# A change to a kernel

A Trainium2 kernel in raw Bass. Each change is traced through the code before it is run; then its result is given, and at the end why.

## The inputs

From the reference program:

~~~python
D_MODEL = 2048
BATCH = 1
SEQ = 256
DEPTH = 1
MIX_WIDTH = D_MODEL
GROUP_WIDTH = MIX_WIDTH // 4
HEAD_DIM = 128
N_HEADS_PER_MIXER = GROUP_WIDTH // HEAD_DIM
CHUNK = 128
SHORT_CONV = 3
CONFORMER_CONV = 31
POOL_WINDOWS = (2, 4, 8, 16)
POOL_GROUP = GROUP_WIDTH // len(POOL_WINDOWS)
D_FF = ((8 * D_MODEL // 3 + 255) // 256) * 256
PLE_DIM = 256
EPS = 1e-6
A_COLS = 2 * GROUP_WIDTH
B_COLS = 3 * GROUP_WIDTH
C_COLS = 2 * GROUP_WIDTH
D_COLS = GROUP_WIDTH
IN_COLS = A_COLS + B_COLS + C_COLS + D_COLS
N_MIXERS = 4
N_SWA = (DEPTH + 3) // N_MIXERS
N_RWKV = (DEPTH + 2) // N_MIXERS
N_MLSTM = (DEPTH + 1) // N_MIXERS
N_FOX = DEPTH // N_MIXERS
SWA_HEAD_DIM = 64
SWA_HEADS = D_MODEL // SWA_HEAD_DIM
SWA_KV_HEADS = SWA_HEADS // 8
SWA_GROUP = SWA_HEADS // SWA_KV_HEADS
SWA_WIDTH = SWA_HEADS * SWA_HEAD_DIM
SWA_KV_WIDTH = SWA_KV_HEADS * SWA_HEAD_DIM
SWA_IN = 2 * SWA_WIDTH + 2 * SWA_KV_WIDTH
SWA_WINDOW = 128
SWA_BLOCK = 128
REL_BUCKETS = 32
RWKV_N_MIX = 6
def setup_inputs(seed=0):
    out = dict(first_inputs(seed))
    for name, value in second_inputs(seed + 1).items():
        if name != "x":
            out[name + "_2"] = value
    return out
def setup_inputs(seed=0):
    import zlib
    import numpy as np
    out = dict(_drawn_inputs(seed))
    spreads = {}
    factors = {'sgu_ln_g': 5.931,
     'sgu_ln_b': 8.0,
     'sgu_b': 4.144,
     'cf_conv_b': 4.358,
     'cf_ln_g': 3.477,
     'cf_ln_b': 8.0,
     'norm_ple_g': 7.846,
     'rel_bias_2': 2.821,
     'swa_norm_2': 4.48,
     'swa_q_gain_2': 8.0,
     'swa_k_gain_2': 8.0,
     'swa_sinks_2': 32.509}
    for name, (base, spread) in spreads.items():
        noise = np.random.default_rng([zlib.crc32(name.encode()), seed]).standard_normal(out[name].shape)
        drawn = base * np.exp(spread * noise) if base else spread * noise
        out[name] = __import__('jax').numpy.asarray(drawn.astype(out[name].dtype))
    for name, factor in factors.items():
        out[name] = (out[name] * factor).astype(out[name].dtype)
    return out
~~~

## The kernel

This version passes the check below. Parts that the changes do not touch are left out, as marked.

~~~python
import numpy as np
from contextlib import ExitStack
import concourse.bass as bass
import concourse.mybir as mybir
F32 = mybir.dt.float32
F32R = mybir.dt.float32r
ALU = mybir.AluOpType
ACT = mybir.ActivationFunctionType
AX = mybir.AxisListType.X
P = 128
D = 2048
S = 256
T = S // P
CW = 512
NG = D // CW
KT = D // P
CK = 2
EPS = 1e-6
RAW = 8
SPL = 4
TAPS = 31
WINDOWS = (2, 4, 8, 16)
HD = 64
HG = 8
# ... lines 25 to 43 left out
START = [sum(n for n, _ in UNITS[:u]) for u in range(len(UNITS) + 1)]
# ... lines 45 to 59 left out
H_PV = {}
for _g in range(4):
    for _r in range(3):
        H_PV[_g, _r] = len(HALVES)
        HALVES += "a"
T_FFN, T_HID, T_PLE, T_SWA, T_K, T_OG = 0, 4, 15, 19, 22, 23
def low_count(n):
# ... lines 67 to 82 stand in the diff
        self.oct, self.a, self.d, self.h, self.turns = oct, a, d, h, turns
    @classmethod
    def at(cls, r, j=0):
        return cls(12 * r + 2 * j, 4 * r + j, 8 * r + j, 0, 4 * r + j)
ONCE = Lap()
# ... lines 88 to 102 left out
def build(nc, x, p, norm_mix_g, w_in, sgu_ln_g, sgu_ln_b, sgu_w, sgu_b, sc_conv_w, cf_conv_w,
# ... lines 104 to 108 left out
    win_v, wout_v, wg_v, wu_v, wd_v = map(rows, (w_in, w_out, w_gate, w_up, w_down))
    wpg_v, wpp_v, swi_v, swo_v = map(rows, (w_ple_gate, w_ple_proj, swa_w_in, swa_w_out))
    x_v = x.rearrange("b (t p) n -> p (b t) n", p=P)
# ... lines 112 to 118 stand in the diff
        def bank(name):
            return ctx.enter_context(nc.psum_tensor(name, [P, 512], F32))
        def sem(name):
            return ctx.enter_context(nc.semaphore(name))
        w_raw = sb("w_raw", [P, RAW, CK, CW])
        w_hi = sb("w_hi", [P, SPL, CK, CW], F32R)
        w_lo = sb("w_lo", [P, SPL, CK, CW], F32R)
# ... lines 126 to 132 stand in the diff
        wide = sb("wide", [P, T, D])
        big = sb("big", [P, D])
        tile = [sb(f"tile{i}", [P, 1024]) for i in range(8)]
        def tok(i):
            return tile[i][:].rearrange("p (t n) -> p t n", t=T)
        def feat(i):
            return tile[i][:].rearrange("p (k n) -> p k n", k=4)
# ... lines 140 to 143 left out
        gqk = sb("gqk", [P, 1])
# ... lines 145 to 150 left out
        ms = sb("ms", [P, 12, 16])
# ... lines 152 to 164 left out
        V_CB, V_LG, V_LB, V_SC, V_PS, V_SB, V_Q, V_K = 80, 84, 88, 92, 104, 108, 112, 113
        R_X, R_SGU, R_CONF, R_FFN, R_PLE, R_FIN, R_SWA, R_K, R_Q = range(9)
# ... lines 167 to 169 left out
        x_in = [sem(f"x_in{c}") for c in range(8)]
        mix_in = sem("mix_in")
        params_in = sem("params_in")
# ... lines 173 to 178 stand in the diff
        used = sem("used")
        left = {"a": sem("left_act"), "d": sem("left_dve")}
        tp_ready = sem("tp_ready")
# ... lines 182 to 201 left out
        q_squares = sem("q_squares")
        scores = sem("scores")
# ... lines 204 to 208 left out
        last_bank = sem("last_bank")
        last_sums = sem("last_sums")
        blocks_done = sem("blocks_done")
# ... lines 212 to 219 stand in the diff
        q_ready = sem("q_ready")
        blocks_out = sem("blocks_out")
        turned_hi = sem("turned_hi")
        turned_lo = sem("turned_lo")
        stored = sem("stored")
        def wait_left(eng, u, lap=ONCE):
# ... lines 226 to 228 left out
        def wait_unit(eng, u, lap=ONCE):
            eng.wait_ge(used, LAST_CHUNK[u] + 8 * lap.oct)
        def wait_low(eng, s, lap=ONCE):
            if s in POOL_LOW:
                eng.wait_ge(low_by_pool, POOL_LOW.index(s) + 1)
            else:
                eng.wait_ge(lo_ready, s + 1 - sum(1 for i in POOL_LOW if i < s) + 8 * lap.oct)
        def taker(h):
            return "a" if HALVES[h] == "a" else "d"
        def wait_half_left(eng, h, lap=ONCE):
            n = sum(1 for i in range(h + 1) if taker(i) == taker(h))
            eng.wait_ge(tp_left[taker(h)], n + (lap.h if taker(h) == "d" else 0))
        def wait_half(eng, h, lap=ONCE):
            eng.wait_ge(tp_ready, h + 1 + lap.h)
# ... lines 243 to 255 left out
        small_loads += [
# ... lines 257 to 259 left out
            (tile[0][V_Q:V_Q + 1, 0:HD], swa_q_gain), (tile[0][V_Q:V_Q + 1, HD:P], swa_q_gain),
            (tile[0][V_K:V_K + 1, 0:HD], swa_k_gain), (tile[0][V_K:V_K + 1, HD:P], swa_k_gain),
            (tile[1][0:TAPS * 4, 0:P], cf_conv_w.rearrange("l k (c p) -> (l k c) p", p=P)),
        ]
        other_loads = [
# ... lines 265 to 268 left out
            (big[:, 0:512], sgu_ln_g.rearrange("l h d -> l (h d)").partition_broadcast(P)),
            (big[:, 512:1024], sgu_ln_b.rearrange("l h d -> l (h d)").partition_broadcast(P)),
# ... lines 271 to 273 left out
        def turn_buffers(n):
# ... lines 275 to 277 left out
                i = 2 * ((n - T_PLE) % 2)
                return tile[2 + i][:], tile[3 + i][:]
            if n == T_K:
# ... lines 281 to 288 stand in the diff
        def quarters(dst):
            return dst.rearrange("p k (t q n) -> p k t q n", t=T, q=4)
        def conv_operands(lag, f):
            col = 4 * (TAPS - 1 - lag) + f
            return feat(0)[:, f, 0:S - lag], cw[:, col:col + 1], vec[:, V_CB + f:V_CB + f + 1]
        block = ctx.enter_context(nc.Block())
# ... lines 295 to 304 stand in the diff
                    sp_.wait_ge(turned_lo, low_count(freed))
                put(n, lap)
                fetch(n, lap)
            def put(n, lap=ONCE):
                sp_.wait_ge(blocks_done, n + 1 + lap.turns)
                sp_.dma_start(parked[:, :], turn_buffers(n)[0]).then_inc(blocks_out, 16)
            def from_quarters(dst, scratch, landed):
                blocks = scratch.rearrange("(q j) (r m) -> r j q m", q=4, r=4)
                for r in range(4):
                    sp_.dma_start(dst[32 * r:32 * (r + 1)].rearrange("p (q m) -> p q m", q=4), blocks[r]).then_inc(landed, 16)
            def fetch(n, lap=ONCE):
                sp_.wait_ge(blocks_out, 16 * (n + 1) + 16 * lap.turns)
# ... lines 317 to 332 stand in the diff
                load(c, win_v, CK * c, CW * IN_ORDER[0])
            for dst, src in small_loads:
                sp_.dma_start(dst, src).then_inc(params_in, 16)
            for u in range(1, 8):
                for c in range(8):
                    load(START[u] + c, win_v, CK * c, CW * IN_ORDER[u])
            for j in range(NG):
                load(START[PROJ_UNIT + j], wpp_v, 0, CW * j)
            for j in range(NG):
                for c in range(8):
                    load(START[OUT_UNIT + j] + c, wout_v, OUT_ROWS[c], CW * j)
                    if j >= 2 and c == 4:
                        move(T_FFN + j - 2)
            def load_pair(s, col, lap=ONCE, n=None):
                for c in range(8):
                    load(s + c, wg_v, CK * c, col, lap)
                for c in range(8):
                    load(s + 8 + c, wu_v, CK * c, col, lap)
                    if n is not None and c == 5:
                        move(n, lap)
            for n, (i, c) in enumerate(WOVEN):
                load(START[FFN_UNIT] + n, (wg_v, wu_v)[i], CK * c, 0)
                if n in (4, 12):
                    move(T_FFN + 2 + n // 8)
            with sp_.Fori(0, 2) as r:
                with sp_.Fori(0, 3) as j:
                    load_pair(START[FFN_UNIT + 2], (r * 4 + j) * CW + CW, Lap.at(r, j), T_HID)
                for n, (d, c) in enumerate(DOWN):
                    load(START[FFN_UNIT + 8] + n, wd_v, r * KT + CK * c, CW * d, Lap.at(r))
                    if n == 12:
                        move(T_HID + 3, Lap.at(r))
                load_pair(START[FFN_UNIT + 12], r * (4 * CW) + 4 * CW, Lap.at(r))
            base = FFN_UNIT + 26
            with sp_.Fori(0, 2) as j:
                load_pair(START[base], j * CW + 9 * CW, Lap(oct=2 * j, turns=j), T_HID + 8)
            for n, (d, c) in enumerate(TAIL):
                load(START[base + 4] + n, wd_v, 2 * KT + CK * c, CW * d)
# ... lines 370 to 373 left out
            for n, (j, c) in enumerate(DOWN):
                load(START[PLE_UNIT] + n, wpg_v, CK * c, CW * j)
# ... lines 376 to 383 left out
                if n == 28:
                    move(T_SWA + 1, freed=T_PLE + 3)
# ... lines 386 to 424 stand in the diff
                sp_.dma_start(out_v[:, :, CW * j:CW * (j + 1)], resid[:, :, CW * j:CW * (j + 1)]).then_inc(stored, 16)
            for t in range(T):
                sp_.wait_ge(last_sums, t + 1)
                sp_.dma_start(out_v[:, t, 3 * CW:], resid[:, t, 3 * CW:]).then_inc(stored, 16)
            sp_.wait_ge(stored, 16 * (NG - 1 + T))
        @block.gpsimd
        def _(pool):
# ... lines 432 to 440 left out
            for dst, src in other_loads:
                pool.dma_start(dst, src).then_inc(late_in, 16)
# ... lines 443 to 446 left out
            def rsqrt(k, src, n, scale):
                pool.wait_ge(want, k + 1)
                pool.tensor_scalar(eps_ms[:, k, 0:n], src, scale, EPS, ALU.mult, ALU.add).then_inc(eps_done, 1)
                pool.wait_ge(eps_done, k + 1)
                pool.tensor_tensor(rs[:, k, 0:n], eps_ms[:, k, 0:n], minus_half[:, 0:n], ALU.pow).then_inc(got, 1)
            rsqrt(R_X, ms[:, R_X, 0:T], T, 1.0 / D)
            pool.wait_ge(bias_sb, 1)
            pool.dma_start(bias_rows, tile[4][0:32, 512:896]).then_inc(bias_out, 16)
            rsqrt(R_SGU, mv[:, :, 1], 8, 1.0)
            rsqrt(R_CONF, cmv[:, :, 1], T, 1.0)
            pool.wait_ge(sgu_ready, 1)
            pool.dma_start(big[:, :], final_norm_g.rearrange("(l n) -> l n", l=1).partition_broadcast(P)).then_inc(bias_in, 16)
            for k in (R_FFN, R_PLE, R_FIN):
                rsqrt(k, ms[:, k, 0:T], T, 1.0 / D)
# ... lines 461 to 472 stand in the diff
            rsqrt(R_K, ms[:, R_K, 0:8], 8, 1.0 / HD)
            for g in range(4):
# ... lines 475 to 493 stand in the diff
                    s_ = scale if isinstance(scale, float) else scale[:, t:t + 1]
                    last = act.activation(dst[:, t], acc[u % 2][t][:], func, scale=s_)
                last.then_inc(left["a"], 1)
            def high(h, dst, gains=None, lap=ONCE, halves=2):
                for i in range(halves):
                    wait_half(act, h + i, lap)
                    if gains is None:
                        last = act.activation(dst[:, 2 * i:2 * i + 2], half_tile(h + i), ACT.Copy)
                    else:
                        for k in range(2):
                            last = act.activation(dst[:, 2 * i + k], half_tile(h + i)[:, k], ACT.Copy,
                                                  scale=gains[:, 2 * i + k:2 * i + k + 1])
                    last.then_inc(feat_hi, 1)
            def turned_high(n, dst, gains=None, lap=ONCE):
                act.wait_ge(turned, 64 * (n + 1) + 64 * lap.turns)
                src, dst = turned_tile(n), quarters(dst)
                if gains is None:
                    for t in range(T):
                        last = act.activation(dst[:, :, t], src[:, :, t], ACT.Copy)
                else:
                    for k in range(4):
                        last = act.activation(dst[:, k], src[:, k], ACT.Copy, scale=gains[:, k:k + 1])
# ... lines 516 to 522 left out
            def keys():
                act.wait_ge(turned, 64 * (T_K + 1))
                for t in range(T):
                    last = act.activation(quarters(feat(3))[:, :, t], turned_tile(T_K)[:, :, t], ACT.Copy)
                last.then_inc(turned_hi, 1)
            def copy(h, dst, scale=1.0):
                for i in range(2):
                    wait_half(act, h + i)
                    act.activation(dst[:, 512 * i:512 * (i + 1)], tp[(h + i) % 2][:], ACT.Copy,
                                   scale=scale).then_inc(tp_left["a"], 1)
# ... lines 533 to 542 left out
            for u in range(8):
                for c in range(8):
# ... lines 545 to 556 left out
                    if (u, c) == (1, 5):
                        wait_half(act, H_INIT + 1)
                        act.activation(hh[:, 12:14], half_tile(H_INIT + 1), ACT.Copy).then_inc(feat_hi, 1)
                        act.wait_ge(bias_psum, 1)
                        act.activation(tile[4][0:32, 512:896], sp[0][0:32, 0:384], ACT.Copy).then_inc(bias_sb, 1)
# ... lines 562 to 571 left out
                    if (u, c) == (6, 1):
                        wait_half_left(act, H_BG + 1)
                        act.activation(hh[:, 0:4], feat(5), ACT.Copy).then_inc(mix_hi, 1)
# ... lines 575 to 587 left out
            for j in range(NG):
                for c in range(8):
# ... lines 590 to 592 left out
                    if (j, c) == (0, 1):
                        wait_half_left(act, H_PO + 1)
                        for i in range(2):
                            wait_half(act, H_CN + i)
                            for k in range(2):
                                f = 2 * i + k
                                last = act.activation(feat(6)[:, f], half_tile(H_CN + i)[:, k], ACT.Silu,
                                                      bias=vec[:, V_LB + f:V_LB + f + 1],
                                                      scale=vec[:, V_LG + f:V_LG + f + 1])
                            last.then_inc(tp_left["a"], 1)
                        wait_half_left(act, H_CN + 1)
                        act.activation(hh[:, 12:16], feat(6), ACT.Copy).then_inc(mix_hi, 1)
# ... lines 605 to 684 left out
            def exp(g, r):
                n = 3 * g + r
                _, h0, nh, nk = ROUNDS[r]
                act.wait_ge(smax, n + 1)
                sv = tile[(2, 6)[n % 2]][:].rearrange("p (h n) -> p h n", h=nh)
                for i in range(nh):
                    act.activation(sv[:, i], sv[:, i], ACT.Exp, bias=negm[:, n, i:i + 1],
                                   accum_out=ssum[:, n, i:i + 1])
                act.activation(ssink[:, n, 0:nh], ssink[:, n, 0:nh], ACT.Exp).then_inc(expd, 1)
            def keep_output(g, r):
                t, h0, nh, _ = ROUNDS[r]
                h = H_PV[g, r]
                wait_half(act, h)
                dst = out_t[:, 4 * g + h0 // 2:4 * g + (h0 + nh) // 2, P * t:P * (t + 1)]
                src = tp[h % 2][:, 0:HD * nh].rearrange("p (q k n) -> p k q n", q=4, n=32)
# ... lines 700 to 710 stand in the diff
                q = slice(4 * g, 4 * g + 4)
                act.activation(oh[:, q], out_t[:, q], ACT.Copy).then_inc(turned_hi, 1)
            for v in range(9):
                for c in range(8):
# ... lines 715 to 725 left out
                    if (v, c) in ((0, 7), (1, 0)):
                        t = v
                        act.wait_ge(x1_ready, 5)
                        act.activation(wide[:, t], resid[:, t], ACT.Square,
                                       accum_out=ssq_x1[:, t:t + 1]).then_inc(squares, 1)
                    if (v, c) == (1, 3):
                        act.wait_ge(prod, 2)
# ... lines 733 to 760 stand in the diff
                    act.wait_ge(blocks_done, T_OG + 3)
                    take(SO_UNIT - 1, tok(1), ACT.Silu, rr)
# ... lines 763 to 767 left out
        def _(dve):
# ... lines 769 to 772 left out
                dve.wait_ge(vstep, steps[0])
            def split(s, lap=ONCE):
# ... lines 775 to 781 stand in the diff
                    dve.wait_ge(feat_hi, hi_count(h + i) + lap.h)
                    if gains is None:
                        last = dve.tensor_tensor(dst[:, 2 * i:2 * i + 2], half_tile(h + i),
                                                 hi[:, 2 * i:2 * i + 2].bitcast(F32), ALU.subtract)
                    else:
                        for k in range(2):
                            f = 2 * i + k
                            last = dve.scalar_tensor_tensor(dst[:, f], half_tile(h + i)[:, k], gains[:, f:f + 1],
                                                            hi[:, f].bitcast(F32), ALU.mult, ALU.subtract)
                    last.then_inc(tp_left["d"], 1)
            def turn(n, src):
                into = turn_buffers(n)[0].rearrange("p (r k t n) -> p k r t n", r=4, k=4, t=T)
                for t in range(T):
                    block = src[:, t].rearrange("p (k r n) -> p k r n", k=4, r=4)
                    last = dve.transpose(into[:, :, :, t], block)
                last.then_inc(blocks_done, 1)
            def turned_low(n, dst, hi, gains=None, lap=ONCE):
                dve.wait_ge(turned_hi, n + 1 + lap.turns)
                src, dst, hi = turned_tile(n), quarters(dst), quarters(hi.bitcast(F32))
                if gains is None:
                    for t in range(T):
                        last = dve.tensor_tensor(dst[:, :, t], src[:, :, t], hi[:, :, t], ALU.subtract)
                else:
                    for k in range(4):
                        for t in range(T):
                            last = dve.scalar_tensor_tensor(dst[:, k, t], src[:, k, t], gains[:, k:k + 1], hi[:, k, t],
                                                            ALU.mult, ALU.subtract)
# ... lines 809 to 831 left out
            def conv_steps(lag):
                for f in range(4):
                    dst, (src, w_, bias) = feat(1)[:, f, lag:S], conv_operands(lag, f)
                    if lag == 0:
                        dve.tensor_scalar(dst, src, w_, bias, ALU.mult, ALU.add).then_inc(conv, 1)
                    else:
                        dve.wait_ge(conv, 4 * (lag - 1) + f + 1)
                        dve.scalar_tensor_tensor(dst, src, w_, dst, ALU.mult, ALU.add).then_inc(conv, 1)
            for u in range(8):
                for c in range(8):
# ... lines 842 to 886 left out
                    if (u, c) == (5, 0):
                        wait_half_left(dve, H_SC + 1)
                        for lag in range(3):
                            for f in range(4):
                                col = V_SC + 4 * (2 - lag) + f
                                src, dst = feat(4)[:, f, 0:S - lag], feat(5)[:, f, lag:S]
# ... lines 893 to 902 left out
                    if (u, c) == (6, 1):
                        dve.wait_ge(mix_hi, 1)
                        dve.tensor_tensor(hl[:, 0:4], feat(5), hh[:, 0:4].bitcast(F32), ALU.subtract).then_inc(mix_ready, 1)
# ... lines 906 to 958 left out
            for t in range(T):
                dve.tensor_scalar(tok(4)[:, t], tp[(H_CB + t) % 2][:], cmv[:, t, 0:1], rs[:, R_CONF, t:t + 1],
                                  ALU.subtract, ALU.mult).then_inc(tp_left["d"], 1)
            for j in range(NG):
                for c in range(8):
# ... lines 964 to 974 left out
                    if (j, c) == (0, 2):
                        dve.wait_ge(mix_hi, 2)
                        dve.tensor_tensor(hl[:, 12:16], feat(6), hh[:, 12:16].bitcast(F32), ALU.subtract).then_inc(mix_ready, 1)
# ... lines 978 to 1036 left out
            for n in range(len(TAIL)):
# ... lines 1038 to 1048 left out
                if n in (14, 16, 22):
                    d = (14, 16, 22).index(n)
                    wait_left(dve, base + 4 + d)
                    turn(T_PLE + d, resid[:, :, CW * d:CW * (d + 1)])
                if n in (19, 22):
                    ple_turned_low((19, 22).index(n))
            def add_gated(j):
                wait_left(dve, PLE_UNIT + j)
                step(dve.tensor_tensor(tok(0), tok(0), wide[:, :, CW * j:CW * (j + 1)], ALU.mult))
                cols = resid[:, :, CW * j:CW * (j + 1)]
                dve.tensor_tensor(cols, cols, tok(0), ALU.add).then_inc(x1_ready, 1)
            for n in range(len(DOWN)):
# ... lines 1061 to 1064 left out
                if n == 4:
                    wait_left(dve, PLE_UNIT - 1)
                    turn(T_PLE + 3, resid[:, :, 3 * CW:])
# ... lines 1068 to 1073 left out
                if n in (18, 20, 28):
                    j = (18, 20, 28).index(n)
                    dve.wait_ge(x1_ready, j + 1)
                    turn(T_SWA + j, resid[:, :, CW * j:CW * (j + 1)])
                if n in (23, 27):
                    swa_turned_low((23, 27).index(n))
            def query_stats(g):
                dve.wait_ge(q_squares, g + 1)
                dve.tensor_reduce(ms[:, R_Q + g, :], tile[5][:].rearrange("p (h n) -> p h n", n=HD), AX,
                                  ALU.add).then_inc(want, 1)
            def turn_queries(g):
# ... lines 1085 to 1100 stand in the diff
                t, h0, nh, nk = ROUNDS[r]
# ... lines 1102 to 1113 stand in the diff
                    last = dve.scalar_tensor_tensor(sv[:, i], src, rs[:, R_Q + g, 8 * t + h:8 * t + h + 1],
                                                    bias[:, h, 0:w][:, ::-1], ALU.mult, ALU.add)
                last.then_inc(scored, 1)
                dve.wait_ge(scored, n + 1)
                step(dve.tensor_reduce(smx[:, n, 0:nh], sv, AX, ALU.max))
                snk = sinks[:, HG * g + h0:HG * g + h0 + nh]
                step(dve.tensor_tensor(smx[:, n, 0:nh], smx[:, n, 0:nh], snk, ALU.max))
                dve.tensor_scalar(negm[:, n, 0:nh], smx[:, n, 0:nh], -1.0, None, ALU.mult)
                dve.tensor_tensor(ssink[:, n, 0:nh], snk, smx[:, n, 0:nh], ALU.subtract).then_inc(smax, 1)
            def denominators(g, r):
                n = 3 * g + r
                _, h0, nh, _ = ROUNDS[r]
                den = rden[:, 3 * g + (r > 0), h0:h0 + nh]
                dve.wait_ge(expd, n + 1)
                step(dve.tensor_tensor(den, ssum[:, n, 0:nh], ssink[:, n, 0:nh], ALU.add))
                step(dve.reciprocal(den, den))
            def scale_gate(g):
                wait_left(dve, SWA_UNIT + 5 + g)
                by = rden[:, 3 * g:3 * g + 2].unsqueeze(3).to_broadcast([P, T, HG, HD])
                gate_ = tile[1][:].rearrange("p (t h n) -> p t h n", t=T, h=HG)
                dve.tensor_tensor(gate_, gate_, by, ALU.mult).then_inc(gate_scaled, 1)
            def turn_gate(g):
                dve.wait_ge(gate_scaled, g + 1)
                turn(T_OG + g, tok(1))
            def gated(g):
                wait_half_left(dve, H_PV[g, 2])
                dve.wait_ge(turned, 64 * (T_OG + g + 1))
                gate_ = turned_tile(T_OG + g)
# ... lines 1142 to 1145 left out
            def og_low(g):
                dve.wait_ge(turned_hi, T_OG + g + 1)
                q = slice(4 * g, 4 * g + 4)
                dve.tensor_tensor(ol[:, q], out_t[:, q], oh[:, q].bitcast(F32), ALU.subtract).then_inc(turned_lo, 1)
            for v in range(9):
                for c in range(8):
# ... lines 1152 to 1159 left out
                    if (v, c) == (0, 6):
                        dve.wait_ge(got, R_FIN + 1)
                        dve.wait_ge(bias_in, 16)
                        for t in range(T):
                            last = dve.scalar_tensor_tensor(resid[:, t], resid[:, t], rs[:, R_FIN, t:t + 1], big[:],
# ... lines 1165 to 1172 left out
                    if (v, c) == (2, 0):
# ... lines 1174 to 1176 left out
                        for t in range(T):
                            last = dve.tensor_reduce(ms[:, R_K, 4 * t:4 * t + 4],
                                                     tok(5)[:, t, 0:256].rearrange("p (h n) -> p h n", n=HD), AX, ALU.add)
                        last.then_inc(want, 1)
                    if (v, c) == (2, 1):
                        dve.wait_ge(got, R_K + 1)
                        for t in range(T):
                            k_ = tok(0)[:, t, 0:256].rearrange("p (h n) -> p h n", n=HD)
                            by = rs[:, R_K, 4 * t:4 * t + 4].unsqueeze(2).to_broadcast([P, 4, HD])
                            kd = tok(2)[:, t].rearrange("p (h d n) -> p h d n", h=4, d=2)
                            for d in range(2):
                                last = dve.tensor_tensor(kd[:, :, d], k_, by, ALU.mult)
# ... lines 1189 to 1221 stand in the diff
                    scale_gate(3)
                    gated(2)
                if n == 4:
# ... lines 1225 to 1233 left out
            for t in range(T):
                dve.wait_ge(last_bank, t + 1)
                cols = resid[:, t, 3 * CW:]
                dve.tensor_tensor(cols, acc[(SO_UNIT + 3) % 2][t][:], cols, ALU.add).then_inc(last_sums, 1)
        @block.tensor
        def _(pe):
            def chunk(s, u, c, xh, xl, lap=ONCE, by_bank=None):
# ... lines 1241 to 1244 left out
                for t in range(T):
                    for k in range(CK):
                        f = CK * c + k
                        dst, tk = acc[u % 2][t][:], slice(P * t, P * (t + 1))
                        pe.matmul(dst, xh[:, f, tk], w_lo[:, s % SPL, k], start=(f == 0), stop=False)
                        pe.matmul(dst, xh[:, f, tk], w_hi[:, s % SPL, k], start=False, stop=False)
                        last = pe.matmul(dst, xl[:, f, tk], w_hi[:, s % SPL, k], start=False,
                                         stop=(f == CK * n - 1))
                    if by_bank is not None:
                        last.then_inc(by_bank, 1)
                if by_bank is None:
# ... lines 1256 to 1292 left out
            def first_chunk(c):
# ... lines 1294 to 1301 left out
                pe.wait_ge(hi_ready, c + 1)
# ... lines 1303 to 1308 left out
                products(yl, w_hi, False, True).then_inc(used, 1)
# ... lines 1310 to 1417 left out
            def score(g, r):
                n = 3 * g + r
                t, h0, nh, nk = ROUNDS[r]
                if n:
                    pe.wait_ge(scored, n)
                if n == 0:
                    pe.wait_ge(turned_hi, T_K + 1)
                if r == 0:
                    pe.wait_ge(q_ready, g + 1)
                w = P * nk
                for i in range(nh):
# ... lines 1429 to 1444 stand in the diff
                        last = pe.matmul(dst, tok(0)[:, k, 256 + HD * g:256 + HD * (g + 1)], turned_probs[:, e, k],
                                         start=(k == 0), stop=(k == nk - 1))
                last.then_inc(tp_ready, 1)
            for v in range(9):
                for c in range(8):
# ... lines 1450 to 1453 left out
                        wait_half_left(pe, H_SWA + 1)
                    chunk(START[u] + c, u, c, hh, hl)
# ... lines 1456 to 1473 stand in the diff
                chunk(START[SO_UNIT] + n, SO_UNIT + d, c, oh, ol, by_bank=last_bank if n == len(DOWN) - 1 else None)
_INS = ["x", "p", "norm_mix_g", "w_in", "sgu_ln_g", "sgu_ln_b", "sgu_w", "sgu_b", "sc_conv_w", "cf_conv_w",
# ... lines 1476 to 1478 left out
def kernel(**inputs):
# ... lines 1480 to 1485 left out
    for name in _INS:
        a = _np.ascontiguousarray(inputs[name])
        arrays[f"in_{name}"] = a
        args.append(nc.dram_tensor(f"in_{name}", a.shape, _mybir.dt.from_np(a.dtype), kind="ExternalInput").ap())
    for name, a in (("buckets", bucket_rows()), ("counts", pool_counts())):
        arrays[f"const_{name}"] = a
        args.append(nc.dram_tensor(f"const_{name}", a.shape, _mybir.dt.float32, kind="ExternalInput").ap())
    out = nc.dram_tensor("out", (1, S, D), _mybir.dt.float32, kind="ExternalOutput").ap()
    bias_rows = nc.dram_tensor("bias_rows", (32, 3 * P), _mybir.dt.float32, kind="Internal").ap()
# ... lines 1495 to 1497 left out
~~~

## The check

Each version is built for the chip and then run in the instruction-level simulator with its race detector on. The run must end, and the outputs must be finite and agree with the reference within bounds. A version can fail by a data race, a semaphore race, a deadlock, NaN or inf, wrong values, a read of memory that it has not written, or a refusal by the build. The simulator fills memory that was never written with NaN and refuses most reads of bytes that still belong to an earlier tile.

## Change 1, to the kernel above

~~~diff
--- before.py
+++ after.py
@@ -67,16 +67,7 @@
     return n + 1 - (n >= T_K)
 ROUNDS = ((0, 0, 8, 1), (1, 0, 4, 2), (1, 4, 4, 2))
 ATT = START[SWA_UNIT]
-ATT_SLOTS = [(ATT + i) % RAW for i in range(RAW - 2)]
-SPARE_SLOTS = [(ATT - 2) % RAW, (ATT - 1) % RAW]
-POOL_LOW = [ATT + 8 * v + c for v in range(3, 7) for c in (4, 6)]
-def slot(s):
-    return s % RAW if s < ATT else ATT_SLOTS[(s - ATT) % (RAW - 2)]
-FILLS, HELD = {}, {}
-for _s in range(START[-1]):
-    _same = [i for i in range(_s) if slot(i) == slot(_s)]
-    FILLS[_s] = len(_same) + 1
-    HELD[_s] = _same[-1] if _same else None
+POOL_LOW = [ATT + 26 + 8 * g + i for g in range(4) for i in (0, 3, 6)]
 BUSY = (35, 40, 47, 56, 57, 60, 61, 62, 63)
 class Lap:
     def __init__(self, oct=0, a=0, d=0, h=0, turns=0):
@@ -112,7 +103,7 @@
     out_v = out.rearrange("b (t p) n -> p (b t) n", p=P)
     parked = nc.dram_tensor("parked", (P, 1024), F32, kind="Internal").ap()
     parked_q = nc.dram_tensor("parked_q", (P, 1024), F32, kind="Internal").ap()
-    parked_p = [nc.dram_tensor(f"parked_p{i}", (P, 1024), F32, kind="Internal").ap() for i in range(3)]
+    parked_p = [nc.dram_tensor(f"parked_p{i}", (P, 1024), F32, kind="Internal").ap() for i in range(4)]
     with ExitStack() as ctx:
         def sb(name, shape, dt=F32):
             return ctx.enter_context(nc.sbuf_tensor(name, shape, dt))
@@ -126,7 +117,11 @@
         with ExitStack() as first:
             yh, yl = (first.enter_context(nc.sbuf_tensor(n, [P, KT, S], F32R)) for n in ("yh", "yl"))
         with ExitStack() as second:
-            spare = [second.enter_context(nc.sbuf_tensor(f"spare{i}", [P, 1024], F32)) for i in range(8)]
+            q_copy = second.enter_context(nc.sbuf_tensor("q_copy", [P, 1024], F32))
+            q_blocked = second.enter_context(nc.sbuf_tensor("q_blocked", [P, 1024], F32))
+            prob = [second.enter_context(nc.sbuf_tensor(f"prob{i}", [P, 1024], F32)) for i in range(2)]
+            other_bias = second.enter_context(nc.sbuf_tensor("other_bias", [P, D], F32))
+            prob += [second.enter_context(nc.sbuf_tensor(f"prob{i}", [P, 1024], F32)) for i in range(2, 4)]
         oh, ol = sb("oh", [P, KT, S], F32R), sb("ol", [P, KT, S], F32R)
         hh, hl = sb("hh", [P, KT, S], F32R), sb("hl", [P, KT, S], F32R)
         resid = sb("resid", [P, T, D])
@@ -173,6 +168,7 @@
         late_in = sem("late_in")
         bias_in = sem("bias_in")
         bias_out = sem("bias_out")
+        bias_tile = [sem(f"bias_tile{i}") for i in range(2)]
         raw_in = [sem(f"raw_in{i}") for i in range(RAW)]
         hi_ready = sem("hi_ready")
         lo_ready = sem("lo_ready")
@@ -212,8 +208,8 @@
         turned = sem("turned")
         low_by_pool = sem("low_by_pool")
         p_blocks = sem("p_blocks")
-        p_out = [sem(f"p_out{i}") for i in range(3)]
-        p_in = [sem(f"p_in{i}") for i in range(3)]
+        p_out = [sem(f"p_out{i}") for i in range(4)]
+        p_in = [sem(f"p_in{i}") for i in range(4)]
         q_blocks = sem("q_blocks")
         q_out = sem("q_out")
         q_in = sem("q_in")
@@ -281,8 +277,10 @@
                 return wide[:, 0, 1024:], wide[:, 0, 1024:]
             i = (n - T_OG) % 2
             return tile[(5, 3)[i]][:], tile[(5, 3)[i]][:]
-        probs = [spare[i][:] for i in (2, 3, 6)]
-        queries = wide[:, 1, 1024:]
+        def bias_of(g):
+            return (big, other_bias)[g % 2][:].rearrange("p (h n) -> p h n", h=HG)
+        def queries(g):
+            return feat(4) if g % 2 == 0 else q_copy[:].rearrange("p (k n) -> p k n", k=4)
         out_t = wide[:].rearrange("p t n -> p (t n)").rearrange("p (k n) -> p k n", k=KT)
         def turned_tile(n):
             return turn_buffers(n)[1].rearrange("p (q k t n) -> p k t q n", q=4, k=4, t=T)
@@ -295,10 +293,10 @@
         @block.sync
         def _(sp_):
             def load(s, view, k, col, lap=ONCE):
-                if HELD[s] is not None:
-                    wait_low(sp_, HELD[s], lap)
-                sp_.dma_start(w_raw[:, slot(s)], view[:, bass.ds(k, CK), bass.ds(col, CW)]).then_inc(
-                    raw_in[slot(s)], 16)
+                if s >= RAW:
+                    wait_low(sp_, s - RAW, lap)
+                sp_.dma_start(w_raw[:, s % RAW], view[:, bass.ds(k, CK), bass.ds(col, CW)]).then_inc(
+                    raw_in[s % RAW], 16)
             def move(n, lap=ONCE, freed=None):
                 if freed is not None:
                     sp_.wait_ge(turned, 64 * n)
@@ -317,16 +315,16 @@
                 from_quarters(turn_buffers(n)[1], parked, turned)
             def put_queries(g):
                 sp_.wait_ge(q_blocks, g + 1)
-                sp_.dma_start(parked_q[:, :], queries).then_inc(q_out, 16)
+                sp_.dma_start(parked_q[:, :], q_blocked[:]).then_inc(q_out, 16)
             def fetch_queries(g):
                 sp_.wait_ge(q_out, 16 * (g + 1))
-                from_quarters(queries, parked_q, q_in)
+                from_quarters(q_blocked, parked_q, q_in)
             def put_probs(n):
                 sp_.wait_ge(p_blocks, n + 1)
-                sp_.dma_start(parked_p[n % 3][:, :], probs[n % 3]).then_inc(p_out[n % 3], 16)
+                sp_.dma_start(parked_p[n % 4][:, :], prob[n % 4][:]).then_inc(p_out[n % 4], 16)
             def fetch_probs(n):
-                sp_.wait_ge(p_out[n % 3], 16 * (n // 3 + 1))
-                from_quarters(probs[n % 3], parked_p[n % 3], p_in[n % 3])
+                sp_.wait_ge(p_out[n % 4], 16 * (n // 4 + 1))
+                from_quarters(prob[n % 4], parked_p[n % 4], p_in[n % 4])
             for c in range(8):
                 cols = slice(S * c, S * (c + 1))
                 sp_.dma_start(resid[:, :, cols], x_v[:, :, cols]).then_inc(x_in[c], 16)
@@ -386,39 +384,41 @@
             for j, col in enumerate(SWA_ORDER):
                 for c in range(8):
                     load(START[SWA_UNIT + j] + c, swi_v, CK * c, CW * col)
-                    if (j, c) == (0, 2):
+                    if (j, c) == (0, 4):
                         move(T_SWA + 2, freed=T_SWA)
-                    if (j, c) == (3, 0):
+                    if (j, c) == (3, 2):
                         put(T_K)
-                    if (j, c) == (3, 2):
+                    if (j, c) == (3, 3):
                         fetch(T_K)
-                    if c == 1 and 3 <= j <= 6:
+                    if c == 1 and 5 <= j <= 8:
+                        put_probs(3 * (j - 5) + 1)
+                    if c == 2 and 5 <= j <= 8:
+                        fetch_probs(3 * (j - 5) + 1)
+                    if c == 3 and 3 <= j <= 6:
                         put_queries(j - 3)
-                    if c == 1 and 5 <= j <= 8:
+                    if c == 4 and 3 <= j <= 6:
+                        fetch_queries(j - 3)
+                    if c == 4 and 5 <= j <= 8:
+                        put_probs(3 * (j - 5) + 2)
+                    if c == 5 and 5 <= j <= 8:
                         fetch_probs(3 * (j - 5) + 2)
-                    if c == 3 and 3 <= j <= 6:
-                        fetch_queries(j - 3)
-                    if c == 3 and 4 <= j <= 7:
+                    if c == 5 and j >= 7:
+                        put(T_OG + j - 7)
+                    if c == 6 and j >= 7:
+                        fetch(T_OG + j - 7)
+                    if c == 6 and 4 <= j <= 7:
                         put_probs(3 * (j - 4))
-                    if c == 3 and j >= 7:
-                        put(T_OG + j - 7)
-                    if c == 5 and 4 <= j <= 7:
+                    if c == 7 and 4 <= j <= 7:
                         fetch_probs(3 * (j - 4))
-                        put_probs(3 * (j - 4) + 1)
-                    if c == 5 and j >= 7:
-                        fetch(T_OG + j - 7)
-                    if c == 7 and 4 <= j <= 7:
-                        fetch_probs(3 * (j - 4) + 1)
-                        put_probs(3 * (j - 4) + 2)
             for n, (d, c) in enumerate(DOWN):
                 load(START[SO_UNIT] + n, swo_v, CK * c, CW * d)
-                if n == 3:
+                if n == 5:
                     put(T_OG + 2)
-                if n == 5:
+                if n == 6:
                     fetch(T_OG + 2)
-                if n == 10:
+                if n == 12:
                     put(T_OG + 3)
-                if n == 12:
+                if n == 13:
                     fetch(T_OG + 3)
             for j in range(NG - 1):
                 wait_left(sp_, SO_UNIT + j)
@@ -461,12 +461,12 @@
             rsqrt(R_SWA, ssq_x1[:], T, 1.0 / D)
             def load_bias(g):
                 src = bass.AP(bias_rows.tensor, g * HG * 3 * P, [[1, P], [3 * P, HG], [1, 2 * P]])
-                pool.dma_start(big[:].rearrange("p (h n) -> p h n", h=HG), src).then_inc(bias_in, 16)
+                pool.dma_start(bias_of(g), src).then_inc(bias_tile[g % 2], 16)
             def weights_low(i):
-                for s in POOL_LOW[2 * i:2 * i + 2]:
-                    pool.wait_ge(hi_ready, s + 1)
-                    pool.tensor_tensor(w_lo[:, s % SPL], w_raw[:, slot(s)], w_hi[:, s % SPL].bitcast(F32),
-                                       ALU.subtract).then_inc(low_by_pool, 1)
+                s = POOL_LOW[i]
+                pool.wait_ge(hi_ready, s + 1)
+                pool.tensor_tensor(w_lo[:, s % SPL], w_raw[:, s % RAW], w_hi[:, s % SPL].bitcast(F32),
+                                   ALU.subtract).then_inc(low_by_pool, 1)
             pool.wait_ge(x1_ready, 1)
             pool.wait_ge(bias_out, 16)
             load_bias(0)
@@ -475,19 +475,24 @@
                 wait_left(pool, SWA_UNIT + 1 + g)
                 pool.tensor_tensor(tile[5][:], tile[1][:], tile[1][:], ALU.mult).then_inc(q_squares, 1)
                 if g:
-                    weights_low(g - 1)
+                    weights_low(3 * g - 2)
+                rsqrt(R_Q + g, ms[:, R_Q + g, :], 16, 1.0 / HD)
+                if g:
+                    weights_low(3 * g - 1)
                 if g:
                     pool.wait_ge(scored, 3 * g)
-                    load_bias(g)
-                rsqrt(R_Q + g, ms[:, R_Q + g, :], 16, 1.0 / HD)
-            weights_low(3)
+                if g < 3:
+                    load_bias(g + 1)
+                weights_low(3 * g)
+            for i in (10, 11):
+                weights_low(i)
         @block.scalar
         def _(act):
             def split(s, lap=ONCE):
-                act.wait_ge(raw_in[slot(s)], 16 * FILLS[s] + 16 * lap.oct)
+                act.wait_ge(raw_in[s % RAW], 16 * (s // RAW + 1) + 16 * lap.oct)
                 if s >= SPL:
                     act.wait_ge(used, s - SPL + 1 + 8 * lap.oct)
-                act.activation(w_hi[:, s % SPL], w_raw[:, slot(s)], ACT.Copy).then_inc(hi_ready, 1)
+                act.activation(w_hi[:, s % SPL], w_raw[:, s % RAW], ACT.Copy).then_inc(hi_ready, 1)
             def take(u, dst, func, scale, lap=ONCE):
                 wait_unit(act, u, lap)
                 for t in range(T):
@@ -700,11 +705,11 @@
                 act.activation(dst.rearrange("p k (q n) -> p k q n", q=4), src, ACT.Copy).then_inc(tp_left["a"], 1)
             def queries_in_place(g):
                 act.wait_ge(q_in, 64 * (g + 1))
-                if g:
-                    act.wait_ge(scores, 3 * g)
-                src = queries.rearrange("p (q k t n) -> p k t q n", q=4, k=4, t=T)
+                if g >= 2:
+                    act.wait_ge(scores, 3 * (g - 1))
+                src = q_blocked[:].rearrange("p (q k t n) -> p k t q n", q=4, k=4, t=T)
                 for t in range(T):
-                    last = act.activation(quarters(feat(4))[:, :, t], src[:, :, t], ACT.Copy, scale=gqk[:, 0:1])
+                    last = act.activation(quarters(queries(g))[:, :, t], src[:, :, t], ACT.Copy, scale=gqk[:, 0:1])
                 last.then_inc(q_ready, 1)
             def og_high(g):
                 act.wait_ge(og_ready, g + 1)
@@ -733,28 +738,28 @@
                         take(SWA_UNIT, tok(0), ACT.Copy, rr)
                     if (v, c) == (2, 6):
                         keys()
-                    if c == 0 and 5 <= v <= 8:
-                        keep_output(v - 5, 2)
-                    if c == 1 and 3 <= v <= 6:
+                    if c == 0 and 3 <= v <= 6:
                         queries_in_place(v - 3)
-                    if c == 2 and 3 <= v <= 6:
-                        exp(v - 3, 0)
+                    if c == 1 and 5 <= v <= 8:
+                        keep_output(v - 5, 1)
+                    if c == 2 and 4 <= v <= 7:
+                        exp(v - 4, 2)
                     if c == 3 and 2 <= v <= 5:
                         take(SWA_UNIT + v - 1, tok(1), ACT.Copy, rr)
                     if c == 3 and v >= 6:
                         if v > 6:
                             act.wait_ge(blocks_done, T_OG + v - 6)
                         take(SWA_UNIT + v - 1, tok(1), ACT.Silu, rr)
-                    if c == 4 and 4 <= v <= 7:
-                        keep_output(v - 4, 0)
+                    if c == 3 and 5 <= v <= 8:
+                        keep_output(v - 5, 2)
                     if c == 4 and 3 <= v <= 6:
-                        exp(v - 3, 1)
+                        exp(v - 3, 0)
                     if c == 4 and v >= 7:
                         og_high(v - 7)
                     if c == 6 and 4 <= v <= 7:
-                        keep_output(v - 4, 1)
-                    if c == 6 and 3 <= v <= 6:
-                        exp(v - 3, 2)
+                        keep_output(v - 4, 0)
+                    if c == 7 and 3 <= v <= 6:
+                        exp(v - 3, 1)
             for n in range(len(DOWN)):
                 split(START[SO_UNIT] + n)
                 if n == 3:
@@ -775,7 +780,7 @@
                 if s in POOL_LOW:
                     return
                 dve.wait_ge(hi_ready, s + 1 + 8 * lap.oct)
-                dve.tensor_tensor(w_lo[:, s % SPL], w_raw[:, slot(s)], w_hi[:, s % SPL].bitcast(F32),
+                dve.tensor_tensor(w_lo[:, s % SPL], w_raw[:, s % RAW], w_hi[:, s % SPL].bitcast(F32),
                                   ALU.subtract).then_inc(lo_ready, 1)
             def low(h, dst, hi, gains=None, lap=ONCE, halves=2):
                 for i in range(halves):
@@ -1085,16 +1090,16 @@
                 wait_left(dve, SWA_UNIT + 1 + g)
                 if g:
                     dve.wait_ge(q_ready, g)
-                into = queries.rearrange("p (r k t n) -> p k r t n", r=4, k=4, t=T)
+                into = q_blocked[:].rearrange("p (r k t n) -> p k r t n", r=4, k=4, t=T)
                 for t in range(T):
                     last = dve.transpose(into[:, :, :, t], tok(1)[:, t].rearrange("p (k r n) -> p k r n", k=4, r=4))
                 last.then_inc(q_blocks, 1)
             def turn_probs(g, r):
                 n = 3 * g + r
                 dve.wait_ge(expd, n + 1)
-                if n >= 3:
-                    wait_half(dve, H_PV[g - 1, r])
-                dve.transpose(probs[n % 3].rearrange("p (r b n) -> p b r n", r=4, n=32),
+                if n >= 4:
+                    wait_half(dve, H_PV[divmod(n - 4, 3)])
+                dve.transpose(prob[n % 4][:].rearrange("p (r b n) -> p b r n", r=4, n=32),
                               tile[(2, 6)[n % 2]][:].rearrange("p (b r n) -> p b r n", r=4, n=32)).then_inc(p_blocks, 1)
             def softmax_max(g, r):
                 n = 3 * g + r
@@ -1102,12 +1107,12 @@
                 dve.wait_ge(scores, n + 1)
                 if r == 0:
                     dve.wait_ge(got, R_Q + g + 1)
-                    dve.wait_ge(bias_in, 16 * (g + 2))
+                    dve.wait_ge(bias_tile[g % 2], 16 * (g // 2 + 1))
                 if n >= 2:
                     dve.wait_ge(p_blocks, n - 1)
                 w = P * nk
                 sv = tile[(2, 6)[n % 2]][:].rearrange("p (h n) -> p h n", h=nh)
-                bias = big[:].rearrange("p (h n) -> p h n", h=HG)
+                bias = bias_of(g)
                 for i in range(nh):
                     src = sp[i % 2][:, w * (i // 2):w * (i // 2) + w]
                     h = h0 + i
@@ -1189,33 +1194,33 @@
                         step(last)
                     if (v, c) == (2, 2):
                         turn(T_K, tok(2))
+                    if c == 0 and 4 <= v <= 7:
+                        softmax_max(v - 4, 2)
                     if c == 1 and 4 <= v <= 7:
-                        turn_probs(v - 4, 2)
-                        denominators(v - 4, 2)
-                    if c == 1 and 3 <= v <= 6:
+                        turn_probs(v - 4, 1)
+                        denominators(v - 4, 1)
+                    if c == 2 and 3 <= v <= 6:
                         softmax_max(v - 3, 0)
                     if c == 3 and 2 <= v <= 5:
                         turn_queries(v - 2)
-                    if c == 3 and 3 <= v <= 6:
-                        softmax_max(v - 3, 1)
                     if c == 3 and v >= 6:
                         scale_gate(v - 6)
                     if c == 3 and v >= 7:
                         gated(v - 7)
+                    if c == 4 and 4 <= v <= 7:
+                        turn_probs(v - 4, 2)
+                        denominators(v - 4, 2)
                     if c == 4 and v >= 7:
                         og_low(v - 7)
                     if c == 5 and 3 <= v <= 6:
-                        turn_probs(v - 3, 0)
-                        softmax_max(v - 3, 2)
+                        softmax_max(v - 3, 1)
                     if c == 5 and v >= 6:
                         turn_gate(v - 6)
-                    if c == 6 and 2 <= v <= 5:
+                    if c == 6 and 3 <= v <= 6:
+                        turn_probs(v - 3, 0)
+                        denominators(v - 3, 0)
+                    if c == 7 and 2 <= v <= 5:
                         query_stats(v - 2)
-                    if c == 6 and 3 <= v <= 6:
-                        denominators(v - 3, 0)
-                    if c == 7 and 3 <= v <= 6:
-                        turn_probs(v - 3, 1)
-                        denominators(v - 3, 1)
             for n in range(len(DOWN)):
                 split(START[SO_UNIT] + n)
                 if n == 3:
@@ -1429,16 +1434,16 @@
                     h = h0 + i
                     rows_ = slice(HD * (h % 2), HD * (h % 2) + HD)
                     last = pe.matmul(sp[i % 2][:, w * (i // 2):w * (i // 2) + w],
-                                     feat(4)[rows_, h // 2, P * t:P * (t + 1)], feat(3)[rows_, g, 0:w],
+                                     queries(g)[rows_, h // 2, P * t:P * (t + 1)], feat(3)[rows_, g, 0:w],
                                      start=True, stop=True)
                 last.then_inc(scores, 1)
             def weigh(g, r):
                 nh, nk = ROUNDS[r][2:]
                 n = 3 * g + r
-                pe.wait_ge(p_in[n % 3], 64 * (n // 3 + 1))
+                pe.wait_ge(p_in[n % 4], 64 * (n // 4 + 1))
                 h = H_PV[g, r]
                 free(h)
-                turned_probs = probs[n % 3].rearrange("p (x e k n) -> p e k x n", e=2, k=nk, n=32)
+                turned_probs = prob[n % 4][:].rearrange("p (x e k n) -> p e k x n", e=2, k=nk, n=32)
                 for k in range(nk):
                     for e in range(2):
                         dst = tp[h % 2][HD * e:HD * (e + 1), 0:HD * nh].rearrange("p (x n) -> p x n", n=32)
@@ -1456,18 +1461,18 @@
                     if (v, c) == (0, 2):
                         pe.wait_ge(x1_ready, 4)
                         to_features(H_SWA, resid[:, :, 3 * CW:])
-                    if c == 0 and 3 <= v <= 6:
+                    if c == 1 and 3 <= v <= 6:
                         score(v - 3, 1)
                     if c == 1 and 4 <= v <= 7:
+                        weigh(v - 4, 0)
+                    if c == 4 and 3 <= v <= 6:
+                        score(v - 3, 2)
+                    if c == 4 and 4 <= v <= 7:
                         weigh(v - 4, 1)
-                    if c == 2 and 3 <= v <= 6:
-                        score(v - 3, 2)
-                    if c == 3 and 4 <= v <= 7:
-                        weigh(v - 4, 2)
                     if c == 6 and 2 <= v <= 5:
                         score(v - 2, 0)
-                    if c == 7 and 3 <= v <= 6:
-                        weigh(v - 3, 0)
+                    if c == 6 and 4 <= v <= 7:
+                        weigh(v - 4, 2)
             for n, (d, c) in enumerate(DOWN):
                 if d == 0 and c in (0, 2, 4, 6):
                     pe.wait_ge(turned_lo, low_count(T_OG + c // 2))
~~~

### Trace

1. Hunks in order.
- `POOL_LOW` becomes twelve chunks `ATT+26+8g+{0,3,6}`; `slot`, `FILLS` and `HELD` go.
- `parked_p`, `p_out` and `p_in` go from 3 to 4.
- Eight `spare` tiles become `q_copy`, `q_blocked`, `prob0..3` and `other_bias`.
- `bias_tile[2]` is added, with `bias_of(g)` and `queries(g)`.
- Loads use `s % RAW` and wait on `s - RAW`.
- The sync moves are rescheduled.
- Pool: `weights_low(i)` handles one chunk, and `load_bias(g+1)` is prefetched.
- Act: `split` is modular; `queries_in_place`, `exp`, `keep_output` move.
- DVE: `softmax_max`, `turn_probs`, `denominators`, `query_stats` move.
- PE: `score` and `weigh` move.

2. Space. Old: 8 x 1024 x 4 = 32768 bytes. New: seven pieces, 6 x 4096 + 8192 = 32768 bytes. There is no growth.

3. Raw slots. Load s waits for the low part of s-8, in slot s%8. Act waits `16*(s//RAW+1)`: for s=8 that is 32, the second fill. The low part also waits for `hi_ready`, so both readers are finished before the refill. `wait_low` sends pool chunks to `low_by_pool` by index. Pool issues index 0; 1,2,3; 4,5,6; 7,8,9; 10,11, which is list order, so the counts hold.

4. Can pool's new work stall PE?
- g=0: `weights_low(0)` is ATT+26 (unit 3, c 2), after `rsqrt(R_Q)`, whose `want` comes from DVE (2,7). DVE reaches it without that chunk.
- g=1: index 1 is ATT+29 (3,5), after the act take at (3,3). Index 2 is ATT+32 (4,0), after `query_stats(1)` at DVE (3,7). Index 3 is ATT+34 (4,2), after scored 3 from DVE (4,0), which needs PE `score(0,2)` at (3,4).
- g=3: index 8 is ATT+48 (6,0), after DVE (5,7). Index 9 is ATT+50 (6,2), after scored 9 from DVE (6,0).
Every producer precedes its consumer.

5. Can PE stall at `score(1,0)`, placed at (3,6)? It needs scored 3, from DVE (4,0), and `q_ready` 2, from act (4,0). Act's split of ATT+32 needs used ATT+29, already met. `put_queries(1)` sits at sync (4,3), whose load waits for the low part of ATT+27. All are reachable. `weigh(0,2)` at (4,6) needs `keep_output(0,0)` at act (4,6), reachable because act may lead by four chunks. The last `fetch_probs(11)` at sync (8,5) feeds PE (7,6), and its load waits for (7,5). No cycle appears.

6. Probability buffers. `turn_probs` n=4 waits for `H_PV[0,0]`, the weigh that read prob0. That weigh waited `p_in[0]` 64, so the fetch of `parked_p[0]` is complete before put 4. n=11 waits for n=7, `H_PV[2,1]`. `softmax_max` waits `p_blocks` n-1 before rewriting tile 2 or 6. Closed.

7. Queries. `queries_in_place(2)` rewrites `feat(4)` after scores 3, the last score of g=0; g=3 waits for 6 before `q_copy`. `turn_queries` waits `q_ready` g before rewriting `q_blocked`, written first by its own transpose. Closed.

8. Bias. `load_bias(0)` fills big and follows `rsqrt(R_SWA)`, hence the x1 work. `load_bias(1)` fills `other_bias`; g=2 refills big after scored 3, g=3 refills the other after scored 6. Waits are 16, 16, 32, 32 on separate semaphores, each with one DMA outstanding. Closed.

9. `tile[1]`, reused each unit by `take(SWA_UNIT + v - 1, tok(1), ...)` at act c 3. For the four groups of queries its readers are DVE `turn_queries` and pool `pool.tensor_tensor(tile[5][:], tile[1][:], tile[1][:], ALU.mult).then_inc(q_squares, 1)`. What orders the pool read before the next take? Before the change act ran `exp(0, 0)` at (3,2), ahead of the take at (3,3). That exp waited `smax`, hence `got`, `want` and `q_squares`. Also `query_stats(0)` sat at DVE (2,6), before the split for (2,7), so used for (2,7) covered it too.

10. After the change, v=3. Act does `queries_in_place(0)` at c 0, nothing attention-related at c 1 and c 2, then the take at c 3, then `exp(0, 0)` only at c 4. The take waits `used` for the last chunk of SWA_UNIT+2, count ATT+24. The split of ATT+27 waits the same count and a raw load behind the low part of ATT+19. `queries_in_place(0)` waits `q_in`, which descends from DVE's transpose at (2,3) and not from pool's multiply.

11. Does used ATT+24 imply `q_squares` 1? PE chunk (2,7) needs DVE's low part of ATT+23. DVE's only wait on `q_squares` is `query_stats(0)`, now at (2,7). The position of split in that DVE loop body is in left-out lines; the printed DOWN loop calls split first. With that order, the low part is issued before the wait and PE can finish unit 2 without pool. PE `score(0,0)` at (2,6) waits only `q_ready` and `turned_hi`. Pool's first low chunk is ATT+26, which PE needs only at (3,2), later than count ATT+24. No edge from pool's read of `tile[1]` to act's write is visible.

12. Other trips. At v=4, act runs `exp(0, 2)` at c 2, whose `smax` 3 comes from DVE (4,0), after `query_stats(1)` at (3,7); that orders squares(1). v=5 and v=6 close alike. DVE's own read is closed by `q_in` at c 0. Only the first reuse, v=3, is open.

13. Tail. put/fetch of `T_OG+2` at n 5/6 wait for low parts of (8,5)/(8,6); `T_OG+3` at 12/13 wait for SO chunks 4/5, no later than before. No hang follows.

14. Weighing. Counts, space and deadlock paths close. The remaining fault is act overwriting `tile[1]` at (3,3) with nothing printed ordering it after pool's squares of group 0, since both former edges moved later. It would be reported as a data race. Doubt remains over the hidden place of DVE's split. Forecast: data race.

Verdict before the run: it fails with a data race (chance of passing: 36 in 100).

### Result

The version failed with a data race.

~~~text
RaceCondition: Single-core race (core 0)
WRITE(tile1) without proper synchronization with prior op READ(tile1) which is Pool instruction #39, but this WRITE is only synchronized with Pool instructions through #38.
Prior Instruction I-1584 :  PL TensorTensor wait:S[left_act]>=27 out=[dt.float32@tile5_set:[[1024, 128], [1, 1024]]] in=[dt.float32@tile1_set:[[1024, 128], [1, 1024]], dt.float32@tile1_set:[[1024, 128], [1, 1024]]] op=AluOpType.mult  update:S[q_squares]++1
Current Instruction I-3043 : ACT Activation wait:S[used]>=420 out=[dt.float32@tile1_set:[[1024, 128], [1, 512]]] in=[dt.float32@acc00_set:[[512, 128], [1, 512]], 0, dt.float32@rr_set:[[2, 128], [1, 1]], 0] func=ActivationFunctionType.Copy 
~~~

## Trying a fix

Steps 9 to 12 found this: pool's READ(tile1) is group 0's multiply with `q_squares`, and the Activation writing `tile1` from `acc00` is `take` at (3,3). A repair needs an edge from `q_squares` to that take, leaving the new schedule alone.

~~~diff
--- before.py
+++ after.py
@@ -746,4 +746,6 @@
                         exp(v - 4, 2)
                     if c == 3 and 2 <= v <= 5:
+                        if v > 2:
+                            act.wait_ge(q_squares, v - 2)
                         take(SWA_UNIT + v - 1, tok(1), ACT.Copy, rr)
                     if c == 3 and v >= 6:
~~~

The takes at v = 3, 4, 5 now wait for 1, 2, 3 squares, so pool has finished reading `tile[1]`. Each multiply needs only the take one unit earlier and pool work whose chunks act split before this wait, so no cycle forms. The next `q_squares` increment follows `left` from the same take, hence no semaphore race. Space is unchanged. The main risk is another ordering fault in the moved schedule that this race hid. Chance of passing: 85 in 100.

The patched version passed the check.

The pass confirms that a wait on `q_squares` removes the reported race; it proves no single value of v, and the patched version was not run on a chip. At v = 3 it cures the fault; at v = 4 and 5 `exp(v - 4, 2)` already gives that order. The forecast's "needs only" is too narrow: the third multiply also follows `pool.wait_ge(scored, 3 * g)` and `rsqrt`'s wait on `want`.

## Why change 1 failed

The rule is in the Trainium skill's page "Trainium Architecture — The Big Picture": engines run in parallel and synchronize only through semaphores, and unsynced access to the same memory is a real hazard. Before the change the order came indirectly, through `exp(v - 3, 0)` at c 2, whose `smax` wait follows DVE's `dve.wait_ge(q_squares, g + 1)`. With DVE's split first in the loop body, the take's `used` wait gave the order as well, because `query_stats(0)` at (2,6) stood ahead of the low part of (2,7); at (2,7) it stands behind it. A chip could therefore square partly overwritten queries; not run.

The trace in hindsight. The real cause was reached. Steps 9 to 11 decided it and hold. Step 11 rested on left-out lines for DVE's split position; the result is consistent with split first, since the `used` wait did not carry `q_squares`. Step 12's claim that only the first reuse is open is not settled by the message, which names one pair, nor by the pass, since the patched version waits at v = 3, 4 and 5 alike; `exp(v - 4, 2)` at c 2 supports it for v = 4 and 5. The patched version keeps the moved schedule whose counts, space and waits steps 2 to 8 closed, and no second fault showed in it.

To carry over. When a reschedule moves an instruction later on an engine, list the waits it gave to the writes and the semaphore increments behind it, and check each reused tile against every reader on other engines, here Pool as well as DVE.
